# A change to a kernel

A Trainium2 kernel in raw Bass. Each change is traced through the code before it is run; then its result is given, and at the end why.

## The inputs

From the reference program:

~~~python
D_MODEL = 1024
BATCH = 1
SEQ = 512
DEPTH = 2
HEAD_DIM = 64
N_TOK_HEADS = 12
N_KV_HEADS = 3
GQA_GROUP = N_TOK_HEADS // N_KV_HEADS
N_MEM_HEADS = 4
N_MEM = 256
Q_W = N_TOK_HEADS * HEAD_DIM
KV_W = N_KV_HEADS * HEAD_DIM
QM_W = N_MEM_HEADS * HEAD_DIM
IN_W = Q_W + 2 * KV_W + QM_W
MIX_WIDTH = Q_W + QM_W
D_FF = -(-8 * D_MODEL // (3 * 256)) * 256
N_MIXERS = 3
BLOCK = 128
A_RADIUS = 128
C_GROUPS = ((128, 1), (512, 4), (2048, 16))
ROPE_THETA = 500000.0
ROPE_DIMS = HEAD_DIM // 4
AXIAL_THETA = 10000.0
GRID_W = 64
EPS = 1e-6
N_A = (DEPTH + 2) // N_MIXERS
N_B = (DEPTH + 1) // N_MIXERS
ATTN_SCALE = HEAD_DIM ** -0.5
DEPTH_2 = 1
RW_HEADS = 8
RW_HEAD_DIM = 64
RW_DIM = RW_HEADS * RW_HEAD_DIM
W_LORA = 64
A_LORA = 64
G_LORA = 128
GN_EPS = 64e-5
MLA_HEADS = 8
QK_NOPE = 64
QK_ROPE = 32
V_HEAD = 64
Q_LORA = 384
KV_LORA = 256
ROPE_THETA_2 = 10000.0
Q_BLOCK = 128
N_GROUPS = 4
EXPERTS_PER_GROUP = 8
N_EXPERTS = N_GROUPS * EXPERTS_PER_GROUP
TOP_K = 2
D_EXPERT = 256
def setup_inputs(seed=0):
    out = dict(first_inputs(seed))
    for name, value in second_inputs(seed + 1).items():
        if name != "x":
            out[name + "_2"] = value
    return out
def setup_inputs(seed=0):
    import zlib
    import numpy as np
    out = dict(_drawn_inputs(seed))
    spreads = {}
    factors = {'mem_norm_g': 2.865,
     'attn_sink': 8.0,
     'qk_norm_g': 7.762,
     'g_ffn_post': 2.87,
     'mix_norm_g_2': 5.446,
     'rw_w_up_2': 27.824,
     'rw_a0_2': 5.454,
     'rw_k_k_2': 24.824,
     'rw_k_a_2': 3.383,
     'rw_gn_w_2': 46.59,
     'rw_gn_b_2': 55.077,
     'mla_g_qa_2': 8.0,
     'mla_g_kva_2': 7.623,
     'ffn_norm_g_2': 14.521,
     'moe_b_group_2': 38.606,
     'moe_b_router_2': 44.701,
     'final_norm_g_2': 7.788}
    for name, (base, spread) in spreads.items():
        noise = np.random.default_rng([zlib.crc32(name.encode()), seed]).standard_normal(out[name].shape)
        drawn = base * np.exp(spread * noise) if base else spread * noise
        out[name] = __import__('jax').numpy.asarray(drawn.astype(out[name].dtype))
    for name, factor in factors.items():
        out[name] = (out[name] * factor).astype(out[name].dtype)
    return out
~~~

## The kernel

This version passes the check below. Parts that the changes do not touch are left out, as marked.

~~~python
from contextlib import ExitStack, nullcontext
import numpy as np
import concourse.bass as bass
from concourse import mybir
F32 = mybir.dt.float32
I32 = mybir.dt.int32
F32R = mybir.dt.float32r
U32 = mybir.dt.uint32
ALU = mybir.AluOpType
ACT = mybir.ActivationFunctionType
AX = mybir.AxisListType.X
P = 128
NT = 4
# ... lines 14 to 49 left out
    up = lambda n: (sc // (2 * n) == tc // (2 * n)) & (sc % (2 * n) < n) & (tc % (2 * n) >= n)
# ... lines 51 to 85 left out
    last = None
# ... lines 87 to 90 left out
    def up(self, *name):
        self.n += self.step
        self.at[name] = self.n
        self.by.last = (self.sem, self.n)
        return self.sem, self.step
# ... lines 96 to 98 left out
def build(nc, I, out, hn_scr, y_scr, x_scr, consts):
    with ExitStack() as ctx:
# ... lines 101 to 104 left out
        pe, vec, act, pool, queue = [Order() for _ in range(5)]
# ... lines 106 to 154 left out
        GR = place("GR", U0 + 20480, P)[0:103, :]
# ... lines 156 to 169 left out
        def bank(e, key, by, step, of=allb):
            b = of.ids[of.n % len(of.ids)]
            of.n += 1
            if freed[b] is not None:
                e.wait_ge(*freed[b][0][freed[b][1]])
            freed[b] = (by, step)
            key = key if isinstance(key, tuple) else (key,)
            assert key not in seat or not Mark.counting, key
            seat[key] = b
            return ps[b]
# ... lines 180 to 186 left out
        def tr(e, o, i):
            n = i.shape[0]
            return e.transpose(o, i, ident[0:n, 0:n])
        def p_unread(e, n, of=allb):
            b = of.ids[of.n % len(of.ids)]
            if freed[b] is not None:
                e.wait_ge(*freed[b][0][freed[b][1]])
            for _ in range(n):
                mm(e, ps[b][:, 0:P], ident, ident, True, True)
# ... lines 196 to 231 left out
        MKV = lambda l: 23 * l
        QKVJ = lambda l, c: 23 * l + 1 + c
# ... lines 234 to 238 left out
        d_const, d_mem, d_gain, d_small, d_first = [mark(n, queue, 16) for n in (
# ... lines 240 to 244 left out
        slot_done = {}
        T16J = [QKVJ(l, 2) for l in range(2)]
        def slot(j):
            return T16f if j in T16J else SL[j % 3][0]
        def load(e, j):
            if j in T16J:
                if j == T16J[1]:
# ... lines 252 to 254 left out
            if j >= 3:
                m, step = slot_done.get(j - 3, (d_ring[0], j - 3))
# ... lines 257 to 259 left out
        def loaded(e, j):
            e.wait_ge(*(d_t16 if j in T16J else d_ring[j % 3])[j])
# ... lines 262 to 276 left out
        p_norm, v_norm = mark("norm_turned", pe), mark("norm_step", vec)
# ... lines 278 to 285 left out
        def v_norm_scaled(e, tag, i):
# ... lines 287 to 289 left out
            e.tensor_scalar(ms, ms, eps6, None, ALU.add).then_inc(*v_norm.up(tag, "ms", i))
            e.wait_ge(*g_pow[tag, i])
            e.tensor_scalar(scr(i), src(i), rs, None, ALU.mult).then_inc(*v_norm.up(tag, "h", i))
        def v_norm_turned(e, tag, i):
            src, nt, D_, scr, g, dst = NORMS[tag]
            for k0 in range(0, D_ // P, 4):
                n = min(4, D_ // P - k0)
                iv = k4(held(tag, i, k0)[:, 0:n * P])
                e.wait_ge(*p_norm[tag, i, k0])
                e.tensor_tensor(dst[:, k0:k0 + n, i * P:(i + 1) * P], iv, g[:, k0:k0 + n].unsqueeze(2).broadcast_to((P, n, P)),
                                ALU.mult).then_inc(*v_norm.up(tag, "out", i, k0))
# ... lines 301 to 309 left out
        def p_norm_tile(e, tag, i):
            src, nt, D_, scr, g, dst = NORMS[tag]
            e.wait_ge(*v_norm[tag, "h", i])
            for k0 in range(0, D_ // P, 4):
                n = min(4, D_ // P - k0)
                bk = bank(e, (tag, i, k0), v_norm, (tag, "out", i, k0))
                for k in range(n):
                    t = tr(e, bk[:, k * P:k * P + P], scr(i)[:, (k0 + k) * P:(k0 + k + 1) * P])
                t.then_inc(*p_norm.up(tag, i, k0))
# ... lines 319 to 334 left out
        def v_take(e, j, n, start=0):
            e.wait_ge(*d_ring[j % 3][j])
            if j in wh_before:
                m, step = slot_done.get(wh_before[j], (d_ring[0], 0))
# ... lines 339 to 347 left out
        def p_mkv_bank(e, l, i, between=lambda k: None):
            loaded(e, MKV(l))
            w = slot_w(512)(slot(MKV(l)))
            bk = bank(e, ("mkv", l, i), a_mkv, ("vm", l, i))
            for k in range(8):
                between(k)
                t = mm(e, bk, MEMT[:, k, i * P:(i + 1) * P], w[:, k, :], k == 0, k == 7)
            t.then_inc(*p_mkv.up("mkv", l, i))
            slot_done[MKV(l)] = (p_mkv, ("mkv", l, 1))
        def a_mkv_bank(e, l, i):
            e.wait_ge(*p_mkv["mkv", l, i])
            bk = held("mkv", l, i)
            e.activation(KM[:, i, :], bk[:, 0:256], ACT.Copy).then_inc(*a_mkv.up("km", l, i))
            e.activation(VM[:, i, :], bk[:, 256:512], ACT.Copy).then_inc(*a_mkv.up("vm", l, i))
        def v_mkv_split(e, l, i, hp):
            e.wait_ge(*a_mkv["km", l, i])
            if (i, hp) != (0, 0):
                e.wait_ge(*p_mkv["kms", l, i if hp else 0, 1 - hp])
            kk = KM[:, i, 128 * hp:128 * hp + 128].rearrange("p (h d) -> p h d", h=2)
            o4 = KMH.rearrange("p (v h r d) -> p v h r d", v=2, h=2, r=2)
            for r in range(2):
                e.tensor_scalar(o4[:, 0, :, r, :].bitcast(I32), kk.bitcast(I32), -4096, None,
                                ALU.bitwise_and).then_inc(*v_mkv.up("hi", l, i, hp, r))
            e.wait_ge(*vec.last)
            for r in range(2):
                e.tensor_tensor(o4[:, 1, :, r, :], kk, o4[:, 0, :, r, :], ALU.subtract).then_inc(
                    *(v_mkv.up("split", l, i, hp) if r else v_mkv.up("lo", l, i, hp)))
        def p_mkv_turn(e, l, i, hp):
            bk = bank(e, ("kms", l, i, hp), a_mkv, ("kms", l, i, hp))
            e.wait_ge(*v_mkv["split", l, i, hp])
            for x in range(4):
                t = tr(e, bk[:, x * P:(x + 1) * P], KMH[:, x * P:(x + 1) * P])
# ... lines 380 to 384 left out
        p_qkv, v_qkv, a_qkv = mark("qkv_bank", pe), mark("qkv_step", vec), mark("qkv_moved", act)
# ... lines 386 to 391 left out
        moved = lambda l, i, c: (a_qkv if on_act(l, i, c) else v_qkv)["out", l, i, c]
        WQ1 = [both(f"WQ1{a}", U0 + c, 1024) for a, c in enumerate((20608, 21632, 22656, 13824))]
        WQ2 = both("WQ2", U0 + 16384, 3072)
        turned_rows = lambda i: lambda ap: ap[:, :, i * P:(i + 1) * P]
        def qkv_halves(c, k):
            if c == 1:
                a = 512 * k
                return WQ1[k // 2][1][:, a % 1024:a % 1024 + 512], SL[QKVJ(0, 1) % 3][1][:, a:a + 512]
            return WQ2[1][:, 384 * k:384 * k + 384], T16r[:, 384 * k:384 * k + 384]
        def v_qkv_half(e, c, a):
            ws = slice(1024 * a, 1024 * a + 1024)
            if a == 0:
                loaded(e, QKVJ(0, c))
            if c == 1:
                v_split(e, WQ1[a], tuple(t[:, ws] for t in SL[QKVJ(0, 1) % 3]), lambda ap: ap, "q", c, a)
            else:
                v_split(e, tuple(t[:, ws] for t in WQ2), (T16f[:, ws], T16r[:, ws]), lambda ap: ap, "q", c, a)
        def a_qkv_half(e, c, a):
            a_split(e, tuple(t[:, 1024 * a:1024 * a + 1024] for t in WQ2) if c == 2 else WQ1[a], lambda ap: ap, "q", c, a)
        def v_x_half(e, i):
            hi, raw = k4(XSC[:, i]), turned_rows(i)(HT)
            e.wait_ge(*p_norm["x", i, 4])
            e.tensor_scalar(hi.bitcast(I32), raw.bitcast(I32), -4096, None, ALU.bitwise_and).then_inc(*v_half.up("x", i, "mask"))
            e.wait_ge(*vec.last)
            e.wait_ge(*p_qkv["qkv", 0, i, 0])
            e.tensor_tensor(turned_rows(i)(k3(HTr)), raw, hi, ALU.subtract).then_inc(*v_half.up("x", i))
        def a_x_half(e, i):
            a_split(e, (XSC[:, i], i4(XSCr)[:, i]), lambda ap: ap, "x", i)
        def p_qkv_bank(e, l, i, c):
            c0, n = CHUNKS[c]
            bk = bank(e, ("qkv", l, i, c), a_qkv if on_act(l, i, c) else v_qkv, ("out", l, i, c))
            if l == 0 and c:
                e.wait_ge(*a_half["x", i])
                for k in range(8):
                    if i == 0:
                        e.wait_ge(*a_half["q", c, k // 2 if c == 1 else (384 * k + 383) // 1024])
                    x = (k4(i4(XSCr)[:, i])[:, k, :], turned_rows(i)(k3(HTr))[:, k, :])
                    t = mm3(e, bk[:, 0:n], x, qkv_halves(c, k), k == 0, k == 7)
            else:
                w = slot_w(n)(slot(QKVJ(l, c)))
                for k in range(8):
                    t = mm(e, bk[:, 0:n], HT[:, k, i * P:(i + 1) * P], w[:, k, :], k == 0, k == 7)
            t.then_inc(*p_qkv.up("qkv", l, i, c))
        def p_qkv_first(e):
            p_norm_tile(e, "x", 0)
            p_norm_tile(e, "x", 1)
            loaded(e, QKVJ(0, 0))
            for i in range(NT):
                e.wait_ge(*v_norm["x", "out", i, 4])
                p_qkv_bank(e, 0, i, 0)
                if i < 2:
                    p_norm_tile(e, "x", i + 2)
            for i in range(2):
                p_norm_tile(e, "mem", i)
            for i in range(NT):
                p_qkv_bank(e, 0, i, 1)
            e.wait_ge(*v_norm["mem", "out", 1, 4])
            p_mkv_bank(e, 0, 0)
            for i in range(NT):
# ... lines 451 to 464 stand in the diff
                    a_qkv_half(e, 1, a)
                a_qkv_bank(e, 0, i, 0)
                if i == 0:
                    for x in range(2):
                        a_x_half(e, x)
            for i in range(2, NT):
                a_x_half(e, i)
            for a in range(3):
                a_qkv_half(e, 2, a)
            for i in range(0, NT, 2):
                a_qkv_bank(e, 0, i, 1)
            a_mkv_bank(e, 0, 0)
# ... lines 477 to 484 stand in the diff
                v_norm_scaled(e, "mem", i)
            for i in range(1, NT, 2):
                for a in range(i - 1, i + 1):
                    v_qkv_half(e, 1, a)
                v_qkv_bank(e, 0, i, 0)
                for x in range(i - 1, i + 1):
                    v_x_half(e, x)
            for i in range(2):
                v_norm_turned(e, "mem", i)
            e.wait_ge(*vec.last)
            for a in range(3):
# ... lines 496 to 541 stand in the diff
            for i in range(NT):
                v_head_norm(e, i)
                if i == 0:
                    v_mkv_split(e, 1, 0, 1)
                e.wait_ge(*vec.last)
                v_prepare(e, 1, 0, i)
        def a_qkv_bank(e, l, i, c):
            c0, n = CHUNKS[c]
            e.wait_ge(*p_qkv["qkv", l, i, c])
            e.activation(QKV[:, i, c0:c0 + n], held("qkv", l, i, c)[:, 0:n], ACT.Copy).then_inc(*a_qkv.up("out", l, i, c))
        def v_qkv_bank(e, l, i, c):
            c0, n = CHUNKS[c]
            e.wait_ge(*p_qkv["qkv", l, i, c])
            e.tensor_copy(QKV[:, i, c0:c0 + n], held("qkv", l, i, c)[:, 0:n]).then_inc(*v_qkv.up("out", l, i, c))
        def v_rotate(e, m, dst1, dst2, x1, x2, c, s, t1, t2, *name):
            e.wait_ge(*vec.last)
            e.tensor_tensor(t1, x1, s, ALU.mult).then_inc(*m.up(*name, 1))
            e.tensor_tensor(t2, x2, s, ALU.mult).then_inc(*m.up(*name, 2))
            e.wait_ge(*vec.last)
            e.tensor_tensor(dst1, x1, c, ALU.mult).then_inc(*m.up(*name, 3))
            e.tensor_tensor(dst2, x2, c, ALU.mult).then_inc(*m.up(*name, 4))
            e.wait_ge(*vec.last)
            e.tensor_tensor(dst1, dst1, t2, ALU.subtract).then_inc(*m.up(*name, 5))
# ... lines 565 to 571 stand in the diff
            x1, x2 = H15[:, :, :, 0:8], H15[:, :, :, 8:16]
            cb = k_("cosp").rearrange("p (i c) -> p i c", i=NT).unsqueeze(2).broadcast_to((P, NT, 15, 8))
            sb_ = k_("sinp").rearrange("p (i c) -> p i c", i=NT).unsqueeze(2).broadcast_to((P, NT, 15, 8))
            v_rotate(e, v_qkv, x1, x2, x1, x2, cb, sb_, TM[:, 0:480].rearrange("p (i h c) -> p i h c", i=NT, c=8),
                     TM[:, 480:960].rearrange("p (i h c) -> p i h c", i=NT, c=8), "ready", 0)
        def v_head_norm(e, i):
# ... lines 578 to 584 stand in the diff
            e.tensor_reduce(ms, sq, AX, ALU.add).then_inc(*v_qkv.up("sum", i))
            e.wait_ge(*vec.last)
            e.tensor_scalar(ms, ms, 1 / 64.0, eps6, ALU.mult, ALU.add).then_inc(*v_qkv.up("mean", i))
            e.wait_ge(*a_qkv["root", i])
            e.reciprocal(rs, ms).then_inc(*v_qkv.up("rs", i))
            e.wait_ge(*vec.last)
            e.tensor_tensor(H, H, rs.unsqueeze(2).broadcast_to((P, 15, 64)), ALU.mult).then_inc(*v_qkv.up("h", i))
            e.wait_ge(*vec.last)
            e.tensor_tensor(H[:, 0:12, :], H[:, 0:12, :], qkg[:, 0:64].unsqueeze(1).broadcast_to((P, 12, 64)),
                            ALU.mult).then_inc(*v_qkv.up("hq", i))
            e.tensor_tensor(H[:, 12:15, :], H[:, 12:15, :], qkg[:, 64:128].unsqueeze(1).broadcast_to((P, 3, 64)),
                            ALU.mult).then_inc(*v_qkv.up("hk", i))
            G5 = QKV[:, i, 0:960].rearrange("p (h a b c) -> p h a b c", a=2, b=2, c=16)
            cx = k_("cosx").rearrange("p (i a c) -> p i a c", i=NT, a=2)[:, i]
            sx = k_("sinx").rearrange("p (i a c) -> p i a c", i=NT, a=2)[:, i]
            v_rotate(e, v_qkv, G5[:, :, :, 0, :], G5[:, :, :, 1, :], G5[:, :, :, 0, :], G5[:, :, :, 1, :],
                     cx.unsqueeze(1).broadcast_to((P, 15, 2, 16)), sx.unsqueeze(1).broadcast_to((P, 15, 2, 16)),
                     TM[:, 32:512].rearrange("p (h a c) -> p h a c", a=2, c=16),
                     TM[:, 512:992].rearrange("p (h a c) -> p h a c", a=2, c=16), "ready", 1, i)
        def a_head_root(e, i):
            ms = TM[:, 0:15]
            e.wait_ge(*v_qkv["mean", i])
            e.activation(ms, ms, ACT.Sqrt).then_inc(*a_qkv.up("root", i))
        p_att, v_att, a_att = mark("att_bank", pe), mark("att_step", vec), mark("att_moved", act)
        AST = [[small(4) for _ in range(5)] for _ in range(2)]
        PTB = T16f.rearrange("p (b k n) -> p b k n", b=2, k=4)
        PTC = at("PTC", 24064, 2048).rearrange("p (k n) -> p k n", k=4)
        def unit(l, g, i):
            u = dict(name=(l, g, i), b=i % 2, scale=SCALE, mask=None, sink=None)
            qs, gb = slice(i * P, (i + 1) * P), g % 2
            if l == 2:
                n = (i + 1) * P
                u.update(n=n, scale=float(MSCALE), mask=k_("causal")[:, 512 - n:512], pt=PTC, o=YMT[:, 2 * g:2 * g + 2, qs],
                         qk=lambda h: [(QTh[0:96, h, qs], KTh[0:96, h, 0:n])],
                         pv=lambda h, k: VV[:, k, 4 * g + h, :], own=True)
                return u
            u.update(pt=PTB[:, u["b"]], o=HT[:, 2 * g:2 * g + 2, qs])
            if g == 3:
                u.update(n=256, qk=lambda h: [(QST[:, gb, h, qs], KMS[:, v, h, :]) for v in range(2)],
                         pv=lambda h, k: VM[:, k, 64 * h:64 * h + 64], own=True)
                return u
            k0, k1 = (max(0, i - 1), min(4, i + 2)) if l == 0 else (0, 4)
            ks = slice(k0 * P, k1 * P)
            u.update(n=(k1 - k0) * P, qk=lambda h: [(QST[:, gb, h, qs], KST[:, gb, v, ks]) for v in range(2)],
                     pv=lambda h, k: QKV[:, k0 + k, 960 + 64 * g:1024 + 64 * g], own=False)
            if l == 0:
                off = 128 if k0 == i else 0
                u.update(sink=slice(4 * g, 4 * g + 4), mask=k_("band")[:, off:off + u["n"]])
            return u
        def order_of(l, g=None):
            return [(l, g_, i) for g_ in (range(4) if g is None else (g,)) for i in range(4)]
        def before(units, n, gap):
            return units[n - gap] if n >= gap else None
        def p_scores(e, u):
# ... lines 639 to 686 left out
        def p_turns(e, u):
            e.wait_ge(*a_att["exp", u["name"], 3])
            for k in range(u["n"] // P):
                bk = bank(e, ("t", u["name"], k), v_att if on_vec(k) else a_att, ("pt", u["name"], k))
                for x, h in enumerate((0, 2, 1, 3)):
                    t = tr(e, bk[:, x * P:(x + 1) * P], PB[:, u["b"], h, k * P:(k + 1) * P])
# ... lines 693 to 710 left out
                e.wait_ge(*p_att["pv", old])
            for k in range(u["n"] // P):
                if not on_vec(k):
                    e.wait_ge(*turned(u, k))
                    e.activation(u["pt"][:, k, :], held("t", u["name"], k), ACT.Copy).then_inc(*a_att.up("pt", u["name"], k))
        def v_turns(e, u, old):
            if old and u["n"] > P:
                e.wait_ge(*p_att["pv", old])
            for k in range(u["n"] // P):
                if on_vec(k):
                    e.wait_ge(*turned(u, k))
                    e.tensor_copy(u["pt"][:, k, :], held("t", u["name"], k)).then_inc(*v_att.up("pt", u["name"], k))
        def p_values(e, u):
            bk = bank(e, ("o", u["name"]), v_att, ("o", u["name"]))
            nk = u["n"] // P
            for k in range(nk):
                if not u["own"]:
                    e.wait_ge(*(v_att if on_vec(k) else a_att)["pt", u["name"], k])
                    for r in range(2):
                        t = mm(e, bk[64 * r:64 * r + 64, 0:256], u["pv"](0, k), u["pt"][:, k, 256 * r:256 * r + 256],
                               k == 0, k == nk - 1)
            if u["own"]:
                for h in range(4):
                    r, m = h % 2, h // 2
                    for k in range(nk):
                        if h == 0:
                            e.wait_ge(*(v_att if on_vec(k) else a_att)["pt", u["name"], k])
                        t = mm(e, bk[64 * r:64 * r + 64, m * P:(m + 1) * P], u["pv"](h, k),
                               u["pt"][:, k, (2 * r + m) * P:(2 * r + m + 1) * P], k == 0, k == nk - 1)
            t.then_inc(*p_att.up("pv", u["name"]))
        def v_out(e, u):
            e.wait_ge(*p_att["pv", u["name"]])
            e.wait_ge(*a_att["r", u["name"]])
            two = lambda ap: ap[:, 0:256].rearrange("p (m q) -> p m q", m=2)
            e.tensor_tensor(u["o"], two(held("o", u["name"])), two(RDEN), ALU.mult).then_inc(*v_att.up("o", u["name"]))
        evac_q = lambda l, g, i: ("q", l, g, i)
        def p_prepare(e, l, g, i):
            hl = HL[i % 2]
            bk = bank(e, ("q", l, g, i), a_att, ("q", l, g, i))
            e.wait_ge(*v_att["ql", l, g, i])
            for h in range(4):
                t = tr(e, bk[:, h * P:(h + 1) * P], hl[:, h * P:(h + 1) * P])
            t.then_inc(*p_att.up("q", l, g, i))
            if g < 3:
                bk = bank(e, ("k", l, g, i), a_att, ("k", l, g, i))
                e.wait_ge(*v_att["kl", l, g, i])
                for v in range(2):
                    t = tr(e, bk[:, v * P:(v + 1) * P], hl[:, 512 + v * P:640 + v * P])
                t.then_inc(*p_att.up("k", l, g, i))
        def hl_before(l, g, i):
            if i >= 2:
                return p_att[("k" if g < 3 else "q"), l, g, i - 2]
            return p_att["k", l, g - 1, i + 2] if g else None
# ... lines 764 to 769 stand in the diff
                e.wait_ge(*hl_before(l, g, i))
            e.tensor_scalar(o4[:, :, 0, :].bitcast(I32), q4.bitcast(I32), -4096, None, ALU.bitwise_and).then_inc(
                *v_att.up("qh", l, g, i))
            e.wait_ge(*vec.last)
            e.tensor_tensor(o4[:, :, 1, :], q4, o4[:, :, 0, :], ALU.subtract).then_inc(*v_att.up("ql", l, g, i))
            if g < 3:
                k2 = QKV[:, i, 768 + 64 * g:832 + 64 * g].unsqueeze(1).broadcast_to((P, 2, 64))
                kv = hl[:, 512:768].rearrange("p (v r d) -> p v r d", v=2, r=2)
                e.tensor_scalar(kv[:, 0].bitcast(I32), k2.bitcast(I32), -4096, None, ALU.bitwise_and).then_inc(
                    *v_att.up("kh", l, g, i))
                e.wait_ge(*vec.last)
                e.tensor_tensor(kv[:, 1], k2, kv[:, 0], ALU.subtract).then_inc(*v_att.up("kl", l, g, i))
        def a_prepare(e, l, g, i):
            gb = g % 2
            if g >= 2:
                e.wait_ge(*p_att["s", (l, g - 2, 3), 3])
            e.wait_ge(*p_att["q", l, g, i])
            e.activation(QST[:, gb, :, i * P:(i + 1) * P], held("q", l, g, i).rearrange("p (h q) -> p h q", h=4),
                         ACT.Copy).then_inc(*a_att.up("q", l, g, i))
            if g < 3:
                e.wait_ge(*p_att["k", l, g, i])
                e.activation(KST[:, gb, :, i * P:(i + 1) * P], held("k", l, g, i)[:, 0:256].rearrange(
                    "p (v q) -> p v q", v=2), ACT.Copy).then_inc(*a_att.up("k", l, g, i))
        def prepared_before(n):
            g = n // 4
            return [(g + 1, i) for i in ((0,), (1,) if g else (0, 1), (2, 3), ())[n % 4]] if g < 3 else []
        MEM_AT = {3: (1, 0), 6: (1, 1)}
        def made_ready(e, l, n, prepare, memory):
            for g, i in prepared_before(n):
                prepare(e, l, g, i)
            if n in MEM_AT:
                memory(e, l, *MEM_AT[n])
        def p_attention(e, l, names):
# ... lines 803 to 811 stand in the diff
                if n + 2 < len(us):
                    if l < 2:
                        made_ready(e, l, n + 2, p_prepare, p_mkv_turn)
                        if (n + 2) % 4 == 0:
                            g = (n + 2) // 4
                            e.wait_ge(*a_att["k" if g < 3 else "q", l, g, 3])
                            if g == 3:
                                e.wait_ge(*a_mkv["kms", l, 1, 1])
                    p_scores(e, us[n + 2])
                p_values(e, u)
        def v_attention(e, l, names, beside=lambda n: None):
            us = [unit(*n) for n in names]
            ahead = 1 if l == 2 else 2
            for n in range(ahead):
                v_maxima(e, us[n], None)
                if l < 2:
                    made_ready(e, l, n + 1, v_prepare, v_mkv_split)
            for n, u in enumerate(us):
                v_divide(e, u)
                if ahead == 1 and n + 1 < len(us):
                    v_maxima(e, us[n + 1], before(names, n + 1, 2))
                if n:
                    v_out(e, us[n - 1])
                v_turns(e, u, before(names, n, 1 if l == 2 else 2))
                if ahead == 2 and n + 2 < len(us):
                    v_maxima(e, us[n + 2], before(names, n + 2, 2))
                if n + 3 < len(us) and l < 2:
                    made_ready(e, l, n + 3, v_prepare, v_mkv_split)
                beside(n)
            v_out(e, us[-1])
        def a_attention(e, l, names, beside=lambda n: None):
# ... lines 843 to 848 stand in the diff
                    a_exps(e, us[n + 1], before(names, n + 1, 2))
                a_turns(e, u, before(names, n, 1 if l == 2 else 2))
                a_divisors(e, u, before(names, n, 1))
                if n + 2 < len(us) and l < 2:
                    made_ready(e, l, n + 2, a_prepare, a_mkv_turn)
                beside(n)
        p_post, v_post, a_post = mark("post_bank", pe), mark("post_step", vec), mark("post_squared", act)
        MS_H, MS, RS, MS2, RS2 = small(8), small(4), small(4), small(4), small(4)
        OB = [place(f"OB{i}", U0 + 8192 + i * D, D) for i in range(NT)]
        XS = [place(f"XS{i}", U0 + 4096 + i * D, D) for i in range(NT)]
        JB, WT = place("JB", U0 + 12288, D), place("WT", U0 + 18432, D)
        ZH, ZL = both("ZH", U0 + 7168, 4096), both("ZL", U0 + 11264, 4096)
        POST = {}
        for l in range(2):
            POST["wo", l] = dict(o=lambda i: OB[i], junk=lambda i: JB, scr=lambda i: XS[i], g=gcol("g_ffn_pre", l),
                                 split=((T16f, T16r), (HTf, HTr)))
            POST["dn", l] = dict(o=lambda i: T16[:, i], junk=lambda i: T16[:, i], scr=lambda i: PB2 if i % 2 else WT,
                                 g=gcol("g_mix_pre", 1) if l == 0 else gcol("mix_norm_g_2"),
                                 split=(ZH, ZL) if l else None)
        def p_post_turn(e, tag, i, of=allb):
            scr = POST[tag]["scr"](i)
            for q in range(2):
                bk = bank(e, (tag, "T", i, q), v_post, (*tag, "out", i, q), of)
                e.wait_ge(*v_post[(*tag, "normed", i)])
                for k in range(4):
                    t = tr(e, bk[:, k * P:k * P + P], scr[:, (4 * q + k) * P:(4 * q + k + 1) * P])
                t.then_inc(*p_post.up(*tag, "T", i, q))
        def a_post_half(e, tag, h, i):
            junk = POST[tag]["junk"](i)
            e.wait_ge(*p_post[(*tag, "bank", h, i)])
            e.wait_ge(*act.last)
            e.activation(junk[:, 512 * h:512 * h + 512], held(*tag, h, i), ACT.Square, scale=1 / 32.0,
                         accum_out=MS_H[:, 4 * h + i:4 * h + i + 1]).then_inc(*a_post.up(*tag, "half", h, i))
        def v_post_half(e, tag, h, i):
            c = slice(512 * h, 512 * h + 512)
            e.wait_ge(*a_post[(*tag, "half", h, i)])
            e.tensor_tensor(POST[tag]["o"](i)[:, c], held(*tag, h, i), ROW[:, c], ALU.mult).then_inc(
                *v_post.up(*tag, "half", h, i))
        def v_post_out(e, tag, i, q):
            g = POST[tag]["g"]
            e.wait_ge(*p_post[(*tag, "T", i, q)])
            e.tensor_tensor(HT[:, 4 * q:4 * q + 4, i * P:(i + 1) * P], k4(held(tag, "T", i, q)),
                            g[:, 4 * q:4 * q + 4].unsqueeze(2).broadcast_to((P, 4, P)), ALU.mult).then_inc(
                *v_post.up(*tag, "out", i, q))
        tile_of = lambda i: lambda ap: k3(ap)[:, :, i * P:(i + 1) * P]
        def v_post_high(e, tag, i):
            hi, lo = POST[tag]["split"]
            e.tensor_scalar(tile_of(i)(hi[0]).bitcast(I32), tile_of(i)(HTf).bitcast(I32), -4096, None,
                            ALU.bitwise_and).then_inc(*v_half.up(*tag, i, "mask"))
        def v_post_low(e, tag, i):
            hi, lo = POST[tag]["split"]
            e.tensor_tensor(tile_of(i)(lo[1]), tile_of(i)(HTf), tile_of(i)(hi[0]), ALU.subtract).then_inc(
                *v_half.up(*tag, i))
        def v_post_step(e, tag, i, mean_beside=lambda: None, square_beside=lambda: None):
# ... lines 903 to 960 left out
        def p_wo(e, l):
# ... lines 962 to 983 left out
            for h in range(2):
                slot_done[WOJ(l, h)] = (p_post, (*tag, "bank", h, 3))
# ... lines 986 to 1060 left out
        def p_gate_up(e, l):
# ... lines 1062 to 1072 left out
            slot_done[GUJ(l, 0)] = (p_gu, (l, 0, 1, 1))
            for c in range(1, 11):
# ... lines 1075 to 1077 left out
                slot_done[GUJ(l, c)] = (p_gu, (l, c, 1, 1))
# ... lines 1079 to 1106 left out
        def p_down(e, l):
# ... lines 1108 to 1117 left out
            for n in range(4):
# ... lines 1119 to 1134 left out
                slot_done[DNJ(l, n)] = (p_post, (*tag, "part", n, 3))
            for n in (4, 5):
                slot_done[DNJ(l, n)] = (p_post, (*tag, "bank", n - 4, 3))
# ... lines 1138 to 1148 left out
            if l == 0:
                p_mkv_bank(e, 1, 0, lambda k: p_post_turn(e, tag, 2) if k == 2 else None)
# ... lines 1151 to 1218 left out
        def p_columns(e):
# ... lines 1220 to 1223 left out
            slot_done[ZJ[0]] = (p_z, ("z", 13))
            halved(e, ("dn", 1), 3)
            for s4, (c0, nc_) in enumerate(ZC):
                if s4 == 0:
                    continue
                if s4 == 1:
# ... lines 1230 to 1233 left out
                    slot_done[ZJ[1]] = (p_z, ("z", c0 + nc_ - 1))
# ... lines 1235 to 1241 left out
                slot_done[ZJ[s4]] = (p_z, ("z", c0 + nc_ - 1))
# ... lines 1243 to 1344 left out
        def p_rows(e, j):
# ... lines 1346 to 1357 left out
            if j == 0:
                p_unread(e, 10, sideb)
# ... lines 1360 to 1489 left out
        def p_front(e, j):
# ... lines 1491 to 1493 left out
            if j == 0:
                p_unread(e, 6, mainb)
# ... lines 1496 to 1514 left out
            for x, src in enumerate((lambda m: v_[:, m * P:(m + 1) * P], lambda m: KH[:, m * P:(m + 1) * P],
                                     lambda m: BH[:, m * P:(m + 1) * P], lambda m: ARt[:, m, 0:128])):
                bk = bank(e, ("T", j, x), a_rw, ("T", j, x), mainb)
                for m in range(4):
                    t = tr(e, bk[:, m * P:(m + 1) * P], src(m))
# ... lines 1520 to 1575 left out
        def p_middle(e, j):
            GM, Vt = GMS[j % 2], VT[j % 2]
            if j == 0:
                p_unread(e, 8, mainb)
# ... lines 1580 to 1799 left out
        def v_angles(e):
# ... lines 1801 to 1804 left out
            e.wait_ge(*d_small["all"])
# ... lines 1806 to 1842 left out
        def p_latent(e, other):
            for name, j_, n, x in (("cq", CQJ, 384, 0), ("ck", CKJ, 288, 0)):
# ... lines 1845 to 1856 left out
                slot_done[j_] = (p_la, (name, 3))
# ... lines 1858 to 1860 left out
            for i in range(NT):
                e.wait_ge(*v_norm["qd", "out", i, 0])
# ... lines 1863 to 1868 left out
            slot_done[QUJ] = (p_la, ("qu", 3, 1))
            loaded(e, KVJ)
            w = slot_w(1024, 0, 2)(slot(KVJ))
            for i in range(NT):
                e.wait_ge(*v_norm["kd", "out", i, 0])
# ... lines 1874 to 1878 left out
            slot_done[KVJ] = (p_la, ("kv", 3, 1))
            for g in range(2):
                for s, src in ((0, QS), (1, KF)):
                    for h in range(4):
# ... lines 1883 to 1886 left out
                        for i in range(4):
                            t = tr(e, bk[0:96, i * P:(i + 1) * P], src[:, i, 4 * g + h, :])
                        t.then_inc(*p_la.up("hT", g, s, h))
                if g == 0:
                    p_unread(e, 12)
# ... lines 1892 to 2010 left out
        def p_branches(e):
            hh = (k3(GX[1]), k3(HTr))
            for q in range(4):
# ... lines 2014 to 2024 left out
                slot_done[BRJ(q)] = (p_ga, ("br", q, 1, 1))
# ... lines 2026 to 2036 left out
                slot_done[GTJ(q)] = (p_ga, ("ga", q, 1, 1))
# ... lines 2038 to 2080 left out
        def p_hn_turn(e, i):
            for q in range(2):
                bk = bank(e, ("hn", i, q), v_ou, ("h", i, q))
                e.wait_ge(*v_ou["hn", i])
                for k in range(4):
                    t = tr(e, bk[:, k * P:k * P + P], HN[i][:, (4 * q + k) * P:(4 * q + k + 1) * P])
# ... lines 2087 to 2094 left out
        def p_out(e):
            for h in range(2):
# ... lines 2097 to 2111 left out
                slot_done[OUTJ(h)] = (p_ou, ("ou", h, 3))
            p_logits(e, 2)
            p_hn_turn(e, 3)
            p_unread(e, 10)
            p_logits(e, 3)
        def v_out_stage(e):
            e.wait_ge(*d_small["all"])
# ... lines 2119 to 2222 left out
        def p_router(e):
            p_unread(e, 13)
# ... lines 2225 to 2231 left out
            p_unread(e, 8)
            p_places(e, "idx", 0, 16, "unused")
            p_unread(e, 20)
# ... lines 2235 to 2434 left out
        def s_first_experts(e):
            m, step = slot_done.get(GTJ(3), (d_ring[0], 0))
# ... lines 2437 to 2478 left out
        def p_expert_x(e, n):
            xg = XG[par(n)]
            for hf in range(2):
                bk = bank(e, ("xT", n, hf), v_mo, ("xT", n, hf), of_block(n))
                e.wait_ge(*d_gat[par(n)][n])
                for k in range(4):
                    t = tr(e, bk[:, k * P:(k + 1) * P], xg.rearrange("p (q k) -> p k q", k=8)[:, 4 * hf + k, :])
# ... lines 2486 to 2559 left out
        def p_expert_down(e, n):
            a, aT = ACTB[n % 2], AT_[n % 2]
            if n == LAST - 1:
                p_unread(e, 8)
# ... lines 2564 to 2568 left out
            for k in range(2):
                t = tr(e, bk[:, k * P:(k + 1) * P], a.rearrange("p (q k) -> p k q", k=2)[:, k, :])
# ... lines 2571 to 2632 left out
        def experts(e, final, ends=(), **parts):
            blocks(e, 0, 16, **parts)
            e.wait_ge(*v_ro["eb"])
            e.wait_ge(*d_fill["all"])
# ... lines 2637 to 2711 left out
        def s_final(e):
            for i in range(NT):
                e.wait_ge(*v_fin["out", i])
                e.dma_start(out_v[:, i, :], X[:, i, :]).then_inc(*d_out[i].up("all"))
            for i in range(NT):
                e.wait_ge(*d_out[i]["all"])
# ... lines 2718 to 2721 left out
        def sync(e):
            for i in range(NT):
                e.dma_start(X[:, i], I["x"][0, i * P:(i + 1) * P, :]).then_inc(*d_x[i].up("all"))
            e.dma_start(C[:, 0:P], consts[:, 0:P]).then_inc(*d_first.up("ident"))
            rows, r0 = [], 0
            for name, l, n in GROWS:
# ... lines 2728 to 2731 left out
                rows.append((GR[r0:r0 + n, :], v))
                r0 += n
            for dst, v in rows[:2]:
                e.dma_start(dst, v).then_inc(*d_first.up("gains"))
            load(e, QKVJ(0, 0))
            e.dma_start(MEMI[:, 0:2, :], I["mem"][0].rearrange("(i p) d -> p i d", p=P)).then_inc(*d_mem.up("all"))
            load(e, MKV(0))
            load(e, QKVJ(0, 1))
            load(e, QKVJ(0, 2))
            e.dma_start(C[:, P:], consts[:, P:]).then_inc(*d_const.up("all"))
            for dst, v in rows[2:]:
                e.dma_start(dst, v).then_inc(*d_gain.up("all"))
            e.dma_start(sink, I["attn_sink"][0].partition_broadcast(P)).then_inc(*d_small.up("all"))
            e.dma_start(qkg, I["qk_norm_g"][0].rearrange("a d -> (a d)").partition_broadcast(P)).then_inc(*d_small.up("all"))
            e.dma_start(rb[:, 0:4], I["moe_b_group_2"][0].partition_broadcast(P)).then_inc(*d_small.up("all"))
            e.dma_start(rb[:, 4:36], I["moe_b_router_2"][0].partition_broadcast(P)).then_inc(*d_small.up("all"))
            e.dma_start(rw[:, :, 0:4], w3(I["moe_w_group_2"][0], 0, 8, 0, 4), allow_slow_non_contiguous=True).then_inc(
                *d_small.up("all"))
            e.dma_start(rw[:, :, 4:36], w3(I["moe_w_router_2"][0], 0, 8, 0, 32)).then_inc(*d_small.up("all"))
            e.dma_start(fg, I["ffn_norm_g_2"][0].rearrange("(p k) -> p k", k=8)).then_inc(*d_small.up("all"))
            e.dma_start(posi.bitcast(I32), I["positions_2"][0].rearrange("(i p) -> p i", p=P),
                        allow_slow_non_contiguous=True).then_inc(*d_small.up("all"))
# ... lines 2754 to 2756 left out
            for j in range(WOJ(0, 0), len(jobs)):
                load(e, j)
                if j in range(GUJ(0, 3), GUJ(0, 9)):
                    b = 4 * (j - GUJ(0, 3))
                    e.dma_start(y_scr[b * P:(b + 4) * P, :], I["x"][0]).then_inc(*d_fill.up("all"))
# ... lines 2762 to 2777 left out
        def tensor(e):
            e.wait_ge(*d_first["gains"])
            tr(e, bank(e, "gc", v_norm, ("gc",))[:, 0:16], GR[0:16]).then_inc(*p_norm.up("gc"))
# ... lines 2781 to 2789 left out
            slot_done[MISCJ] = (p_rw, ("gate", 3))
# ... lines 2791 to 2796 left out
        def vector(e):
            e.wait_ge(*p_norm["gc"])
            e.tensor_copy(GC[:, 0:16], held("gc")[:, 0:16]).then_inc(*v_norm.up("gc"))
# ... lines 2800 to 2816 left out
        def scalar(e):
            for i in range(NT):
                e.wait_ge(*d_x[i]["all"])
                a_norm_tile(e, "x", i)
            e.wait_ge(*d_mem["all"])
# ... lines 2822 to 2839 left out
        def gpsimd(e):
            e.memset(nhalf, -0.5).then_inc(*g_pow.up("half"))
            e.wait_ge(*g_pow["half"])
            def norm(tag):
                for i in range(NORMS[tag][1]):
                    g_root(e, NS[tag][0][:, i:i + 1], NS[tag][1][:, i:i + 1], v_norm[tag, "ms", i], tag, i)
# ... lines 2846 to 2858 left out
            e.wait_ge(*d_fill["all"])
# ... lines 2860 to 2906 left out
~~~

## The check

Each version is built for the chip and then run in the instruction-level simulator with its race detector on. The run must end, and the outputs must be finite and agree with the reference within bounds. A version can fail by a data race, a semaphore race, a deadlock, NaN or inf, wrong values, a read of memory that it has not written, or a refusal by the build. The simulator fills memory that was never written with NaN and refuses most reads of bytes that still belong to an earlier tile.

## Change 1, to the kernel above

~~~diff
--- before.py
+++ after.py
@@ -451,14 +451,13 @@
                 p_qkv_bank(e, 0, i, 2)
                 if i % 2 == 0:
                     p_mkv_turn(e, 0, 0, i // 2)
+                if i:
+                    p_prepare(e, 0, 0, i - 1)
             for c in range(2):
                 slot_done[QKVJ(0, c)] = (p_qkv, ("qkv", 0, 3, c))
-            p_mkv_bank(e, 0, 1)
-            slot_done[T16J[0]] = slot_done[MKV(0)]
+            p_prepare(e, 0, 0, 3)
             e.wait_ge(*d_gain["all"])
             tr(e, bank(e, "gains", v_norm, ("gains",))[:, 0:103], GR).then_inc(*p_norm.up("gains"))
-            for i in range(NT):
-                p_prepare(e, 0, 0, i)
         def a_qkv_first(e):
             for i in range(0, NT, 2):
                 for a in range(i, i + 2):
@@ -477,8 +476,9 @@
             for i in (0, 2):
                 a_qkv_bank(e, 0, i, 2)
                 a_mkv_turn(e, 0, 0, i // 2)
-            a_mkv_bank(e, 0, 1)
-            for i in range(NT):
+                if i == 0:
+                    a_prepare(e, 0, 0, 0)
+            for i in range(1, NT):
                 a_prepare(e, 0, 0, i)
         def v_qkv_first(e):
             for i in range(2):
@@ -496,46 +496,55 @@
                 v_qkv_half(e, 2, a)
             for i in range(1, NT, 2):
                 v_qkv_bank(e, 0, i, 1)
-            for i in (1, 3):
-                v_mkv_split(e, 0, 0, i // 2)
-                v_qkv_bank(e, 0, i, 2)
             e.wait_ge(*d_const["all"])
             v_rope_first(e)
             e.wait_ge(*d_small["all"])
             e.tensor_scalar(nsink, sink, -1.0, None, ALU.mult).then_inc(*v_qkv.up("nsink"))
+            e.wait_ge(*vec.last)
+            for i in range(2):
+                v_prepare(e, 0, 0, i)
+            for i in (1, 3):
+                v_mkv_split(e, 0, 0, i // 2)
+                v_qkv_bank(e, 0, i, 2)
+                if i == 1:
+                    for x in (2, 3):
+                        v_prepare(e, 0, 0, x)
             e.wait_ge(*p_norm["gains"])
             e.tensor_copy(GC[:, 16:103], held("gains")[:, 16:103]).then_inc(*v_norm.up("gains"))
             e.wait_ge(*vec.last)
-            for i in range(NT):
-                v_prepare(e, 0, 0, i)
         def p_qkv_second(e):
             for i in range(NT):
                 e.wait_ge(*v_post["dn", 0, "out", i, 1])
-                for c in range(3):
+                for c in range(3 if i < 2 else 2):
                     if i == 0:
                         loaded(e, QKVJ(1, c))
                     p_qkv_bank(e, 1, i, c)
                 if i < 2:
                     p_mkv_turn(e, 1, 0, i)
-                if i:
-                    p_prepare(e, 1, 0, i - 1)
+                if i % 2:
+                    p_prepare(e, 1, 0, i // 2)
             for c in range(2):
                 slot_done[QKVJ(1, c)] = (p_qkv, ("qkv", 1, 3, c))
-            p_mkv_bank(e, 1, 1)
-            slot_done[T16J[1]] = slot_done[MKV(1)]
-            p_unread(e, 12)
-            p_prepare(e, 1, 0, 3)
+            for i in (2, 3):
+                p_qkv_bank(e, 1, i, 2)
+                p_prepare(e, 1, 0, i)
         def a_qkv_second(e):
             a_mkv_bank(e, 1, 0)
             for i in range(NT):
-                for c in range(3):
+                for c in range(2):
                     a_qkv_bank(e, 1, i, c)
                 if i < 2:
+                    a_head_root(e, i)
+                    a_qkv_bank(e, 1, i, 2)
                     a_mkv_turn(e, 1, 0, i)
-                if i:
-                    a_prepare(e, 1, 0, i - 1)
-                a_head_root(e, i)
-            a_mkv_bank(e, 1, 1)
+                if i == 2:
+                    a_head_root(e, 2)
+                if i % 2:
+                    a_prepare(e, 1, 0, i // 2)
+            a_qkv_bank(e, 1, 2, 2)
+            a_head_root(e, 3)
+            a_prepare(e, 1, 0, 2)
+            a_qkv_bank(e, 1, 3, 2)
             a_prepare(e, 1, 0, 3)
         def v_qkv_second(e):
             v_mkv_split(e, 1, 0, 0)
@@ -565,7 +574,7 @@
             e.tensor_tensor(dst2, dst2, t1, ALU.add).then_inc(*m.up(*name))
         def v_rope_first(e):
             for i in range(NT):
-                for c in range(3):
+                for c in range(2):
                     if on_act(0, i, c):
                         e.wait_ge(*a_qkv["out", 0, i, c])
             H15 = QKV[:, :, 0:960].rearrange("p i (h d) -> p i h d", d=64)
@@ -578,7 +587,7 @@
             H = QKV[:, i, 0:960].rearrange("p (h d) -> p h d", d=64)
             sq = PBf[:, 0:960].rearrange("p (h d) -> p h d", d=64)
             ms, rs = TM[:, 0:15], TM[:, 16:31]
-            e.wait_ge(*a_qkv["out", 1, i, 2])
+            e.wait_ge(*a_qkv["out", 1, i, 1])
             e.wait_ge(*vec.last)
             e.tensor_tensor(sq, H, H, ALU.mult).then_inc(*v_qkv.up("sq", i))
             e.wait_ge(*vec.last)
@@ -764,6 +773,8 @@
         def v_prepare(e, l, g, i):
             hl = HL[i % 2]
             c0 = 256 * g if g < 3 else 1152
+            if g == 3:
+                e.wait_ge(*moved(l, i, 2))
             q4 = QKV[:, i, c0:c0 + 256].rearrange("p (h d) -> p h d", h=4)
             o4 = hl[:, 0:512].rearrange("p (h v d) -> p h v d", h=4, v=2)
             if hl_before(l, g, i):
@@ -803,9 +814,13 @@
             us = [unit(*n) for n in names]
             for n in range(2):
                 if n and l < 2:
-                    p_unread(e, 8 - l)
+                    p_mkv_bank(e, l, 1)
+                    slot_done[T16J[l]] = slot_done[MKV(l)]
                     made_ready(e, l, n, p_prepare, p_mkv_turn)
                 p_scores(e, us[n])
+            if l < 2:
+                for i in range(NT):
+                    e.wait_ge(*moved(l, i, 2))
             for n, u in enumerate(us):
                 p_turns(e, u)
                 p_divisors(e, u)
@@ -843,6 +858,7 @@
             us = [unit(*n) for n in names]
             a_exps(e, us[0], None)
             if l < 2:
+                a_mkv_bank(e, l, 1)
                 made_ready(e, l, 1, a_prepare, a_mkv_turn)
             for n, u in enumerate(us):
                 if n + 1 < len(us):
~~~

### Trace

1. Hunks in diff order.
 - `p_qkv_first`: `p_prepare(e, 0, 0, i - 1)` moves inside the chunk-2 loop, after `p_mkv_turn`. `p_mkv_bank(e, 0, 1)` and the T16J `slot_done` line leave. `p_prepare(e, 0, 0, 3)` precedes the gains transpose. PSUM banks, p_att, p_mkv.
 - `a_qkv_first`: `a_mkv_bank(e, 0, 1)` leaves and `a_prepare(e, 0, 0, 0)` moves between chunk-2 moves. QST, KST, VM.
 - `v_qkv_first`: rope, nsink and `v_prepare` 0, 1 move ahead of the splits and chunk-2 moves; `v_prepare` 2, 3 go after the i == 1 trip. HL, KMH.
 - `p_qkv_second`, `a_qkv_second`: chunk 2 of tiles 2 and 3 is postponed, prepares are moved, `p_mkv_bank(e, 1, 1)`, `p_unread(e, 12)` and `a_mkv_bank(e, 1, 1)` leave.
 - `v_rope_first`: waits on chunks 0 and 1 only.
 - `v_head_norm`: waits on chunk 1.
 - `v_prepare`: for g == 3, a wait on `moved(l, i, 2)`.
 - `p_attention`: `p_mkv_bank(e, l, 1)` replaces `p_unread`, and waits on `moved` for all tiles come after the first scores.
 - `a_attention`: `a_mkv_bank(e, l, 1)` after the first exps.

2. `p_qkv_first`, PE queue of the chunk-2 loop.
 - i=0: `p_qkv_bank(e, 0, 0, 2)`, `p_mkv_turn(e, 0, 0, 0)`.
 - i=1: `p_qkv_bank(e, 0, 1, 2)`, `p_prepare(e, 0, 0, 0)`.
 - i=2: `p_qkv_bank(e, 0, 2, 2)`, `p_mkv_turn(e, 0, 0, 1)`, `p_prepare(e, 0, 0, 1)`.
 - i=3: `p_qkv_bank(e, 0, 3, 2)`, `p_prepare(e, 0, 0, 2)`, and after the loop `p_prepare(e, 0, 0, 3)`.
 The turn waits with `e.wait_ge(*v_mkv["split", l, i, hp])`, here ("split", 0, 0, 0) and then ("split", 0, 0, 1). Each prepare increments p_att for "q" and then "k". These are the first p_att increments printed, so in that order "k",0,0,0 would be 2 and "k",0,0,1 would be 4.

3. `v_qkv_first`, vector queue of the same stretch: rope, nsink, `v_prepare` 0, `v_prepare` 1, then the loop.
 - i=1: `v_mkv_split(e, 0, 0, 0)`, `v_qkv_bank(e, 0, 1, 2)`, `v_prepare` 2, `v_prepare` 3.
 - i=3: `v_mkv_split(e, 0, 0, 1)`, `v_qkv_bank(e, 0, 3, 2)`.
 Only two HL buffers exist in use, `hl = HL[i % 2]`, so `v_prepare` 2 and 3 wait through `e.wait_ge(*hl_before(l, g, i))`. For i >= 2, `hl_before` returns `p_att[("k" if g < 3 else "q"), l, g, i - 2]`: ("k", 0, 0, 0) for tile 2 and ("k", 0, 0, 1) for tile 3.

4. Question: do the two queues cross? First trips: PE waits at turn hp=0 for split hp=0. The vector queue reaches it after `v_prepare` 0 and 1, for which `hl_before` gives None (g = 0, i < 2). The split needs `a_mkv["km", 0, 0]`, produced by `a_mkv_bank(e, 0, 0)`, which ACT issues before its own chunk-2 moves. So split hp=0 lands, PE turns it, runs chunk 2 of tile 1 and then prepare 0; `v_prepare` 2 gets its ("k", 0, 0, 0). The first half closes.

5. Middle trip. PE at i=2 runs chunk 2 of tile 2, then stops in `p_mkv_turn(e, 0, 0, 1)` until ("split", 0, 0, 1). Vector, still in trip i=1, has issued `v_prepare` 2 and stops at the head of `v_prepare` 3 until ("k", 0, 0, 1). That increment belongs to `p_prepare(e, 0, 0, 1)`, which stands behind the stopped turn on PE. The split belongs to trip i=3 on vector, which stands behind the stopped `v_prepare` 3. Each waits for an instruction queued after the other's wait.

6. Can either wait be met some other way? ("split", 0, 0, 1) is raised only by `v_mkv.up("split", l, i, hp)` on vector. Every later v_mkv increment is behind the blocked instruction. Earlier v_mkv steps are the hi, lo and split of hp=0, four increments, and the wait needs the eighth. p_att is raised by PE only (`p_att, v_att, a_att = mark("att_bank", pe)...`), and only prepare 0 has run, so it stands at 2 against a need of 4. The Trainium skill's PSUM page says VectorE is a strict FIFO and MATMULs start and complete in program order; nothing lets prepare 1 pass the turn, since only an LDWEIGHTS may be pulled ahead and the semaphore wait holds the queue. The cycle does not depend on timing.

7. In the old order the splits of both hp came before any `v_prepare`, and the PE prepares came after all turns, so no such crossing existed; the move created it.

8. ACT nearby: `a_mkv_turn(e, 0, 0, 1)` after chunk 2 of tile 2 waits on PE's hp=1 turn, so ACT stops as well. It is a follower of the cycle.

9. Is something met before that? `v_rope_first` on `QKV[:, :, 0:960]` reads only chunks 0 and 1 (columns 0 to 1024 with widths 512, 512, 384), and both are waited for on the ACT tiles, while the vector's own moves precede `e.wait_ge(*vec.last)`. Nsink is followed by `e.wait_ge(*vec.last)` before the prepares. No race appears in the stretch ahead of the block.

10. Remaining places, briefly. In `p_qkv_second`, i=1 turns hp=1 before `p_prepare(e, 1, 0, 0)`; on vector, `v_mkv_split(e, 1, 0, 1)` follows `v_head_norm` 0 and precedes `v_prepare` 0, so that one does not cross. For g = 0 of layer 0, V is columns 960 to 1024, inside chunk 1; the later V heads are covered by the `moved` waits before `p_values`. `v_prepare` for g == 3 has its own wait. The mkv bank's slot is released in `p_attention` after its matmuls. No operand's memory or engine changes kind.

11. Weighing: the crossing of steps 5 and 6 is certain on every schedule and occurs in the first layer, before any attention work. PE, vector and then ACT stop for ever. The forecast is a deadlock, reported by the build or by the simulator.

Verdict before the run: it deadlocks (chance of passing: 2 in 100).

### Result

The version deadlocked.

~~~text
DeadlockException: Deadlock detected!
simulate(): machine quiescent with 41 timeline(s) still parked — deadlock:
  core 0 I-1276: parked on SemWait { wait: SyncWait { sync_type: semaphore, id: 124, ant_name: Some("mkv_split"), wait_mode: sem_ge_imm, wait_value: Some(8), wait_reg: None }, receive_overhead_ns: 29 }
  core 0 I-12947: parked on SemWait { wait: SyncWait { sync_type: semaphore, id: 129, ant_name: Some("att_bank"), wait_mode: sem_ge_imm, wait_value: Some(4), wait_reg: None }, receive_overhead_ns: 7 }
  core 0 I-140: parked on SemWait { wait: SyncWait { sync_type: semaphore, id: 123, ant_name: Some("mkv_bank"), wait_mode: sem_ge_imm, wait_value: Some(4), wait_reg: None }, receive_overhead_ns: 0 }
[cut]
~~~

## Trying a fix

Steps 5 and 6 found it: `mkv_split` at 8 is PE's wait in the hp=1 turn, and `att_bank` at 4 is the vector wait in `v_prepare` 3. The message is cut. Placing tile 3's prepare after the hp=1 split keeps the early prepares and PE's order.

~~~diff
--- before.py
+++ after.py
@@ -507,7 +507,5 @@
                 v_mkv_split(e, 0, 0, i // 2)
                 v_qkv_bank(e, 0, i, 2)
-                if i == 1:
-                    for x in (2, 3):
-                        v_prepare(e, 0, 0, x)
+                v_prepare(e, 0, 0, 2 + i // 2)
             e.wait_ge(*p_norm["gains"])
             e.tensor_copy(GC[:, 16:103], held("gains")[:, 16:103]).then_inc(*v_norm.up("gains"))
~~~

`v_prepare` 2 needs only `p_prepare` 0. The hp=1 split then needs only the hp=0 turn, so PE passes its hp=1 turn, runs `p_prepare` 1 and chunk 2 of tile 3, and raises what `v_prepare` 3 awaits. The layer 1 order shows no crossing. The remaining risk is memory shared at left-out placements: `HL`, `QST`, `KST` and the rope's `TM` are now written earlier, and the mkv bank is read later. That keeps the chance below certain. Chance of passing: 77 in 100.

The patched version gave wrong values.

~~~text
output 0 (1, 512, 1024): relative error 1.414e+00 (under 2e-2 is asked for); farthest at (0, 380, 648): -20.917024612426758 for 29.19352149963379
~~~

### A second try, on top of the first

The first fault is gone: the run ends, and a fault that the deadlock hid now shows. Error 1.414 on output 0 suggests whole operands replaced, with no race reported. Before the change, PE transposed `GR` ahead of every `p_prepare`, and vector waited for `p_norm["gains"]` ahead of every `v_prepare`. The change put prepares first on both queues, so `HL`, `QST` and `KST` are written before `GR` is read. `GR` starts at U0 + 20480; that one of them shares it is likely, as their placements are left out. PE waits for `ql` and `kl` before the transpose, so an overwrite by `HL` would be ordered and silent, spoiling columns 16 to 102 of `GC`. The repair is to read `GR` before all prepares. Transposing before the chunk-2 loop does so, with the copy before the first `v_prepare`.

~~~diff
--- before.py
+++ after.py
@@ -448,4 +448,6 @@
             e.wait_ge(*v_norm["mem", "out", 1, 4])
             p_mkv_bank(e, 0, 0)
+            e.wait_ge(*d_gain["all"])
+            tr(e, bank(e, "gains", v_norm, ("gains",))[:, 0:103], GR).then_inc(*p_norm.up("gains"))
             for i in range(NT):
                 p_qkv_bank(e, 0, i, 2)
@@ -457,6 +459,4 @@
                 slot_done[QKVJ(0, c)] = (p_qkv, ("qkv", 0, 3, c))
             p_prepare(e, 0, 0, 3)
-            e.wait_ge(*d_gain["all"])
-            tr(e, bank(e, "gains", v_norm, ("gains",))[:, 0:103], GR).then_inc(*p_norm.up("gains"))
         def a_qkv_first(e):
             for i in range(0, NT, 2):
@@ -501,4 +501,6 @@
             e.wait_ge(*d_small["all"])
             e.tensor_scalar(nsink, sink, -1.0, None, ALU.mult).then_inc(*v_qkv.up("nsink"))
+            e.wait_ge(*p_norm["gains"])
+            e.tensor_copy(GC[:, 16:103], held("gains")[:, 16:103]).then_inc(*v_norm.up("gains"))
             e.wait_ge(*vec.last)
             for i in range(2):
@@ -508,6 +510,4 @@
                 v_qkv_bank(e, 0, i, 2)
                 v_prepare(e, 0, 0, 2 + i // 2)
-            e.wait_ge(*p_norm["gains"])
-            e.tensor_copy(GC[:, 16:103], held("gains")[:, 16:103]).then_inc(*v_norm.up("gains"))
             e.wait_ge(*vec.last)
         def p_qkv_second(e):
~~~

Vector waits for the `GR` transpose before writing `HL`, and `a_prepare` 0 follows a PE increment placed after it, so no prepare can spoil `GR`. The gains DMAs should need no PE progress, and with eight banks in the ring each reuse waits for a release already reachable. The main doubt is the hidden overlap: the wrong values may instead come from an operand of the postponed `p_mkv_bank`, such as `MEMT`. Chance of passing: 72 in 100.

The patched version passed the check.

The run confirms that the deadlock and the wrong values are both gone; the patched version was not run on a chip. The patch cures both and keeps the early prepares, giving up only tile 3's place ahead of the second split and the late gains transpose. Which buffer shares `GR` is a guess at left-out placements. "`HL`, `QST` and `KST` are written before `GR` is read" is proven in full for `HL` alone: the transpose has no direct wait on ACT's prepares. The two gains moves were not tested apart.

## Why change 1 failed

Each queue runs in order, so a wait holds everything behind it. The PSUM skill page states it for VectorE (strict FIFO) and for program-order MATMULs. In the earlier kernel the layer 0 splits of memory tile 0, for hp=0 and hp=1, preceded every prepare on vector, and that kept the two queues from crossing.

The second rule is that a read must precede the reuse of its bytes. A semaphore order that puts the overwrite first is no race, so, unless the simulator refuses the read, the run ends with wrong values. Before the change, vector waited for `p_norm["gains"]` ahead of its first `v_prepare`, and PE's transpose preceded every layer 0 `p_prepare`, so scratch written by the prepares could share `GR`. That it does share is likely, from the wrong values and their cure; the placements are left out.

A chip would hang too in the failing version (not run): the hang page lists unsatisfiable semaphore waits as a cause. With the cycle alone mended, it would likely give wrong values.

The trace in hindsight. The forecast of a deadlock was right, by the real cause: steps 5 and 6 decide it and hold, and the counts of 8 and 4 stand in the message.

Step 8 rests on the body of `a_mkv_turn`, which is left out. The second run, with only tile 3's prepare moved, ended, which bears out step 4's first half and step 10's finding that the second layer does not cross.

The trace missed a second fault. Step 1 notes that `p_prepare(e, 0, 0, 3)` precedes the gains transpose, but no step asks what the prepares write before `GR` is read. Step 9 looks for a race ahead of the block only, and step 10 never returns to the gains lines. The patched version passed once their order was restored.

To carry over. When work on two in-order queues is interleaved anew, list each queue's waits and increments per trip and check that no wait stands ahead of an increment that the other queue needs before it can raise what the wait is for. Buffer-reuse waits such as `hl_before` with two buffers belong in that list. For each write moved earlier, ask also which reads it has now passed: a wait that looks unrelated may have guarded shared scratch.
